# A change to a kernel

A Trainium2 kernel in raw Bass for eight cores. Each change is traced through the code before it is run; then its result is given, and at the end why.

## The inputs

From the reference program:

~~~python
D_MODEL = 1024
BATCH = 1
SEQ = 2048
DEPTH = 1
MIX_WIDTH = D_MODEL
ATTN_WIDTH = MIX_WIDTH // 2
POOL_WIDTH = MIX_WIDTH - ATTN_WIDTH
DIFF_HEADS = 4
DIFF_HEAD_DIM = ATTN_WIDTH // (2 * DIFF_HEADS)
DIFF_V_DIM = 2 * DIFF_HEAD_DIM
POOL_WINDOWS = (2, 4, 8, 16)
POOL_GROUPS = len(POOL_WINDOWS)
POOL_GROUP_DIM = POOL_WIDTH // POOL_GROUPS
MEM_LEN = 256
CROSS_HEADS = 4
CROSS_HEAD_DIM = D_MODEL // CROSS_HEADS
D_FF = 4 * D_MODEL
ROPE_THETA = 10000.0
EPS = 1e-6
Q_BLOCK = 128
NEG_INF = -1e30
IN_COLS = 3 * ATTN_WIDTH + POOL_WIDTH
kernel_name = 'hymba_diffattn_pool_crossmem_layer'
_drawn_inputs = setup_inputs
def setup_inputs(seed: int = 0) -> dict:
    key = jax.random.key(seed)
    ks = jax.random.split(key, 24)
    L, D = DEPTH, D_MODEL
    return {
        'x': jax.random.normal(ks[0], (BATCH, SEQ, D), jnp.float32),
        'mem': jax.random.normal(ks[1], (BATCH, MEM_LEN, D), jnp.float32),
        'norm_mix_pre': _gain(ks[2], (L, D)),
        'w_in': _nrm(ks[3], (L, D, IN_COLS), D),
        'lambda_q1': 0.1 * jax.random.normal(ks[4], (L, DIFF_HEAD_DIM), jnp.float32),
        'lambda_k1': 0.1 * jax.random.normal(ks[5], (L, DIFF_HEAD_DIM), jnp.float32),
        'lambda_q2': 0.1 * jax.random.normal(ks[6], (L, DIFF_HEAD_DIM), jnp.float32),
        'lambda_k2': 0.1 * jax.random.normal(ks[7], (L, DIFF_HEAD_DIM), jnp.float32),
        'subln_gain': _gain(ks[8], (L, DIFF_V_DIM)),
        'pool_w': _nrm(ks[9], (L, POOL_GROUPS, POOL_GROUP_DIM, POOL_GROUP_DIM), POOL_GROUP_DIM),
        'pool_scale': 1.0 + 0.1 * jax.random.normal(ks[10], (L, POOL_WIDTH), jnp.float32),
        'w_out': _nrm(ks[11], (L, MIX_WIDTH, D), MIX_WIDTH),
        'norm_mix_post': _gain(ks[12], (L, D)),
        'norm_cross_pre': _gain(ks[13], (L, D)),
        'norm_mem': _gain(ks[14], (L, D)),
        'w_cq': _nrm(ks[15], (L, D, D), D),
        'w_ckv': _nrm(ks[16], (L, D, 2 * D), D),
        'w_co': _nrm(ks[17], (L, D, D), D),
        'norm_cross_post': _gain(ks[18], (L, D)),
        'norm_mlp_pre': _gain(ks[19], (L, D)),
        'w_up': _nrm(ks[20], (L, D, D_FF), D),
        'w_down': _nrm(ks[21], (L, D_FF, D), D_FF),
        'norm_mlp_post': _gain(ks[22], (L, D)),
    }
def setup_inputs(seed=0):
    import zlib
    import numpy as np
    out = dict(_drawn_inputs(seed))
    spreads = {}
    factors = {'lambda_k1': 3.617,
     'lambda_q2': 3.838,
     'subln_gain': 5.472,
     'norm_mix_post': 3.946,
     'norm_cross_pre': 4.543,
     'norm_mem': 3.268,
     'norm_cross_post': 47.537,
     'norm_mlp_pre': 56.551,
     'norm_mlp_post': 85.33}
    for name, (base, spread) in spreads.items():
        noise = np.random.default_rng([zlib.crc32(name.encode()), seed]).standard_normal(out[name].shape)
        drawn = base * np.exp(spread * noise) if base else spread * noise
        out[name] = __import__('jax').numpy.asarray(drawn.astype(out[name].dtype))
    for name, factor in factors.items():
        out[name] = (out[name] * factor).astype(out[name].dtype)
    return out
~~~

## The kernel

This version passes the check below. Parts that the changes do not touch are left out, as marked.

~~~python
from contextlib import ExitStack
import math
import numpy as np
import concourse.bass as bass
from concourse import mybir
F32 = mybir.dt.float32
F32R = mybir.dt.float32r
ALU = mybir.AluOpType
ACT = mybir.ActivationFunctionType
AX = mybir.AxisListType
CORES = 8
P = 128
D = 1024
S = 2048
KD = D // P
TILES = S // P
X_HALVES = (slice(0, KD // 2), slice(KD // 2, KD))
HEADS = 4
HD = 64
# ... lines 20 to 28 left out
CHD = D // CH
MEM = 256
MT = MEM // P
FF = 4 * D
EPS = 1e-6
LAM_INIT = 0.8 - 0.6 * math.exp(-0.3 * 0)
BANK = 512
TOK = 2 * P
UNIT = 2048
W_K, W_V, W_Q, W_U = range(4)
Q_AFTER, U_AFTER = 2, 4
ROTATIONS = [("k", t) for t in range(Q_AFTER + 1)] + [("q", 0), ("q", 1)] + [("k", t) for t in range(Q_AFTER + 1, TILES)]
ROTATION = {what: n for n, what in enumerate(ROTATIONS)}
MIX_ORDER = (2, 3, 0, 1)
FFU = FF // 256
STEPS = ([("ck", h) for h in range(CH)] + [("mix", n) for n in MIX_ORDER] + [("cv", 0), ("cv", 1)]
         + [("cq", h) for h in range(CH)] + [("cv", 2), ("cv", 3)] + [("co", n) for n in range(KD // 2)] + [("up", 0)]
         + [s for i in range(1, FFU) for s in (("up", i), ("down", i - 1))] + [("down", FFU - 1)])
AT = {step: s for s, step in enumerate(STEPS)}
# ... lines 48 to 62 left out
ROW = {row: i for i, row in enumerate(ROWS)}
# ... lines 64 to 71 left out
VS = {step: n for n, step in enumerate(VALUE_STEPS)}
# ... lines 73 to 85 left out
def gap_after(t, what):
    g = 2 * (t - FIRST_GAP) - (1 if what == W_K else 0)
    if g < 0:
        return None, None, None
    h, c = g // 2, g % 2
    row = (h, 0, c) if h < HEADS else None
    moved = (h - 1, 0, c) if 1 <= h <= HEADS else None
# ... lines 93 to 98 stand in the diff
STAT = {what: n for n, what in enumerate(SQUARES)}
STATS = len(SQUARES)
NORM_STAT = STAT["mix_z", 0]
def product(pe, out, w_hi, w_lo, x_hi, x_lo, start, stop):
# ... lines 103 to 117 left out
def build(nc, a, out):
    with ExitStack() as stack:
        def sb(name, shape, dtype=F32):
            return stack.enter_context(nc.sbuf_tensor(name, shape, dtype))
        def sem(name):
            return stack.enter_context(nc.semaphore(name))
        sizes = (16384, 8192, 16384, 13824)
        first = (nc.sbuf_base + 31) // 32 * 32
        KEYS, VALUES, WORK, SIDE = (first + 4 * sum(sizes[:n]) for n in range(4))
        sb("regions", [P, sum(sizes)])
        def place(name, region, at, *shape, dtype=F32):
            return shaped(nc.alloc_sbuf_tensor_at(name, [P, int(np.prod(shape))], dtype, offset=region + 4 * at)[:, :], shape)
        def w_place(part, what, k):
            at = {"hi": 0, "lo": BANK}[part]
            if what in (W_K, W_V):
                return place(f"w_{part}{what}_{k}", WORK, (what * KD + k) * 2 * BANK + at, BANK, dtype=F32R)
            return place(f"w_{part}{what}_{k}", KEYS, k * S + S // 2 + at, BANK, dtype=F32R)
        w_hi, w_lo = ([[w_place(part, what, k) for k in range(KD)] for what in range(4)] for part in ("hi", "lo"))
        keys_raw = place("keys_raw", KEYS, 0, COMPS, S)
        w_raw = [keys_raw[:, :, S // 2 if what == W_V else S // 4:][:, :, :BANK] for what in range(4)]
        own_hi = place("own_hi", VALUES, 3584, KD, OWN, dtype=F32R)
        own_lo = place("own_lo", VALUES, 3584 + KD * OWN, KD, OWN, dtype=F32R)
        own_raw = place("own_raw", VALUES, 3584 - KD * OWN, KD, OWN)
        own_rows = place("own_rows", SIDE, 7680, 3, D)
        kst = place("kst", KEYS, 0, COMPS, TILES, P, dtype=F32R)
        v_all = place("v_all", VALUES, 0, TILES, AW)
        x_raw = place("x_raw", SIDE, 0, KD, P)
        x_raw_1 = place("x_raw_1", VALUES, 0, KD, P)
        x_raw_2 = place("x_raw_2", SIDE, 9728, KD, P)
        x_at = (2048, 4096, 7680)
        x_hi = [place(f"x_hi{b}", SIDE, at, KD, P, dtype=F32R) for b, at in enumerate(x_at)]
        x_lo = [place(f"x_lo{b}", SIDE, at + 1024, KD, P, dtype=F32R) for b, at in enumerate(x_at)]
        x_row = place("x_row", SIDE, 1024, D)
        rotated = [place(f"rotated{b}", SIDE, 6144 + BANK * b, COMPS, HD) for b in range(2)]
# ... lines 152 to 163 left out
        u_a, u_b = (in_keys(f"u_{n}", c, 0, GROUPS, 2, SPAN) for c, n in enumerate("ab"))
# ... lines 165 to 169 left out
        pw_hi = in_keys("pw_hi", 6, BANK, GROUPS, P, dtype=F32R)
        pw_lo = in_keys("pw_lo", 7, 0, GROUPS, P, dtype=F32R)
        mem_diag = place("mem_diag", VALUES, 7936, 2, P)
        mem_rstd_b = place("mem_rstd_b", VALUES, 7680, MEM)
        o_n = [place(f"o_n{r}", SIDE, at, AW) for r, at in enumerate((7168, 8704))]
# ... lines 175 to 178 left out
        e0_b = [place(f"e0_b{b}", region, 0, 4, BANK) for b, region in enumerate((WORK, SIDE))]
        e1_b = place("e1_b", WORK, 2048, 4, BANK)
        aT_b = [place(f"aT_b{s}", SIDE, 6144 + BANK * s, 4, P) for s in range(2)]
# ... lines 182 to 184 left out
        raws = [place(f"raws{s}", *at, UNIT) for s, at in
                enumerate(((WORK, 8192), (WORK, 10240), (SIDE, 4096), (SIDE, 2048)))]
        ring_place = ((KEYS, 8192), (KEYS, 12288), (WORK, 0), (WORK, 12288), (WORK, 4096), (SIDE, 2048))
        ring_hi = [place(f"ring_hi{s}", region, at, UNIT, dtype=F32R) for s, (region, at) in enumerate(ring_place)]
        ring_lo = [place(f"ring_lo{s}", region, at + UNIT, UNIT, dtype=F32R)
                   for s, (region, at) in enumerate(ring_place)]
        ckT_hi = place("ckT_hi", KEYS, 0, KD, MEM, dtype=F32R)
        ckT_lo = place("ckT_lo", KEYS, 2048, KD, MEM, dtype=F32R)
        cv_hi = place("cv_hi", KEYS, 4096, MT, D, dtype=F32R)
        cv_lo = place("cv_lo", KEYS, 6144, MT, D, dtype=F32R)
# ... lines 195 to 201 left out
        oT_hi = place("oT_hi", VALUES, 0, HEADS, TOK, dtype=F32R)
        oT_lo = place("oT_lo", VALUES, 1024, HEADS, TOK, dtype=F32R)
        probs = place("probs", VALUES, 2048, 2, D)
        cqT_hi = place("cqT_hi", VALUES, 4096, KD, TOK, dtype=F32R)
        cqT_lo = place("cqT_lo", VALUES, 6144, KD, TOK, dtype=F32R)
        hT = place("hT", SIDE, 9728, KD, 2, TOK, dtype=F32R)
        hT_hi, hT_lo = hT[:, :, 0], hT[:, :, 1]
        coT_hi, coT_lo = hT_hi, hT_lo
        pT_hi = place("pT_hi", SIDE, 0, KD, TOK, dtype=F32R)
        pT_lo = place("pT_lo", SIDE, 2048, KD, TOK, dtype=F32R)
        gain_cross_post = place("gain_cross_post", SIDE, 6144, D)
# ... lines 213 to 218 stand in the diff
        up_part = [place(f"up_part{s}", VALUES, BANK * s, 2, TOK) for s in range(2)]
        up_sum = [place(f"up_sum{s}", VALUES, 2560 + BANK * s, 2, TOK) for s in range(2)]
        up_rows = place("up_rows", VALUES, 2048, BANK)
        squared = [place(f"squared{s}", VALUES, 1024 + BANK * s, 2, TOK) for s in range(2)]
        mask_then_gain = sb("mask_then_gain", [P, D])
# ... lines 224 to 241 left out
        rstd = sb("rstd", [P, STATS])
        rstd2 = sb("mlp_rstd2", [P, 2])
        root_scale = sb("mlp_root_scale", [P, 2])
# ... lines 245 to 247 left out
        ps = stack.enter_context(nc.psum_tensor("banks", [P, 8, BANK], F32))
# ... lines 249 to 257 left out
        ms_done, eps_done, rstd_done = sem("ms_done"), sem("eps_done"), sem("rstd_done")
# ... lines 259 to 281 left out
        ring_hi_done, ring_lo_done, step_mm, half_mm = (sem("ring_hi_done"), sem("ring_lo_done"), sem("step_mm"),
                                                        sem("half_mm"))
# ... lines 284 to 288 left out
        half_squared, half_eps_done, z_scaled, x_new = (sem("half_squared"), sem("half_eps_done"), sem("z_scaled"),
                                                       sem("x_new"))
# ... lines 291 to 293 left out
            sem("probs_done"))
        pT_mm, pT_hi_done, pT_lo_done = sem("pT_mm"), sem("pT_hi_done"), sem("pT_lo_done")
        coT_mm, coT_hi_done, coT_lo_done = sem("coT_mm"), sem("coT_hi_done"), sem("coT_lo_done")
        up_rows_mm, up_rows_copied = sem("up_rows_mm"), sem("up_rows_copied")
        up_copied, summed = sem("up_copied"), sem("summed")
# ... lines 299 to 305 stand in the diff
        def k_bank(t):
            return {1: 5, 2: 3, TILES - 2: 3, TILES - 1: 4}.get(t, 0)
        def x_buffer(t):
            return 2 if t in (HEAD - 1, TILES - 1) else t % 2
        def v_bank(t):
            return 4 if t == 1 else 1
        WIDE_BANK = {"mix": (0, 4), "co": (6, 0), "down": (2, 4)}
# ... lines 313 to 323 left out
        def tall_bank(kind, n):
            return ps[:, TALL_BANK[kind][n % 4]]
        XT = [(norm, r, bank, range(sum(XT_SIZES[norm][r][:n]), sum(XT_SIZES[norm][r][:n + 1])))
              for norm in range(2) for r, banks in enumerate(XT_BANK[norm]) for n, bank in enumerate(banks)]
        def xt_groups(norm, tile):
            return [(n, bank, ks) for n, (m, r, bank, ks) in enumerate(XT) if (m, r) == (norm, tile)]
# ... lines 330 to 342 left out
        with nc.Block() as block:
            @block.sync
            def _(sp):
                def w_load(what):
                    if what > W_V:
                        sp.wait_ge(w_lo_done, KD * (W_K + 1 if what == W_Q else W_Q + 1))
                    for n in range(KD // 2):
                        ks = slice(2 * n, 2 * n + 2)
# ... lines 351 to 364 left out
                def row_load(what):
                    n = KEY_ROWS.index(what)
                    if n:
                        sp.wait_ge(ms_done, STAT[KEY_ROWS[n - 1]] + 1)
# ... lines 369 to 388 left out
                for n in range(4):
                    ks = slice(2 * n, 2 * n + 2)
# ... lines 391 to 407 left out
                for n, name in enumerate(("lambda_q1", "lambda_k1", "lambda_q2", "lambda_k2")):
                    sp.dma_start(lam_in[:, n], a[name].partition_broadcast(P)).then_inc(lam_in_done, 16)
                sp.dma_start(sub_gain[:], a["subln_gain"].partition_broadcast(P)).then_inc(lam_in_done, 16)
                for t in range(4, TILES):
# ... lines 412 to 421 left out
                    if ("mem", t - MEM_AFTER) in STAT:
                        row_load(("mem", t - MEM_AFTER))
                sp.wait_ge(x_lo_done, 2 * TILES)
                sp.wait_ge(ms_done, NORM_STAT)
# ... lines 426 to 450 left out
                sp.dma_start(x_own, a["own_x"].rearrange("(t p) n -> p t n", p=P)).then_inc(x_own_in, 16)
                for j in range(9, AT["up", 0]):
                    unit_load(j)
                sp.wait_ge(step_mm, AT["cv", 2] + 1)
# ... lines 455 to 466 stand in the diff
                pool.memset(eps_c[:], EPS).then_inc(const_done, 1)
                pool.wait_ge(const_done, 3)
                def inverse_rms(n, rows=P):
                    pool.wait_ge(ms_done, n + 1)
                    col = slice(n, n + 1)
                    pool.tensor_tensor(mean_eps[:rows, col], mean_sq[:rows, col], eps_c[:rows], ALU.add
                                       ).then_inc(eps_done, 1)
                    pool.wait_ge(eps_done, n + 1)
                    pool.tensor_tensor(rstd[:rows, col], mean_eps[:rows, col], minus_half[:rows, 0:1], ALU.pow
                                       ).then_inc(rstd_done, 1)
                for n in range(NORM_STAT):
                    inverse_rms(n, 2 * HALO if n == STAT["own", 2] else P)
                    if n == STAT["own", 2]:
# ... lines 480 to 487 left out
                def inverse_rms_halves(norm, r, nth):
                    n, m = STAT[norm, r], 2 * nth + r
                    col, first_half = slice(n, n + 1), half_sq[:, m:m + 1]
                    pool.wait_ge(half_squared, m + 1)
                    pool.tensor_tensor(first_half, first_half, eps_c[:], ALU.add).then_inc(half_eps_done, 1)
                    pool.wait_ge(half_eps_done, m + 1)
                    pool.wait_ge(ms_done, n + 1)
                    pool.tensor_tensor(mean_eps[:, col], mean_sq[:, col], first_half, ALU.add).then_inc(eps_done, 1)
                    pool.wait_ge(eps_done, n + 1)
                    pool.tensor_tensor(rstd[:, col], mean_eps[:, col], minus_half[:, 0:1], ALU.pow).then_inc(rstd_done, 1)
                for nth, (z, x) in enumerate((("mix_z", "mix_x"), ("co_z", "co_x"))):
                    for r in range(2):
                        inverse_rms_halves(z, r, nth)
                    for r in range(2):
                        inverse_rms(STAT[x, r])
                pool.wait_ge(rstd_done, STAT["co_x", 1] + 1)
                rows_rstd = rstd[:, STAT["co_x", 0]:STAT["co_x", 1] + 1]
                pool.tensor_tensor(rstd2[:], rows_rstd, rows_rstd, ALU.mult).then_inc(power_done, 1)
                pool.wait_ge(power_done, 1)
# ... lines 507 to 512 stand in the diff
                    for k in ks:
                        if what == W_K:
                            act.wait_ge(first_w_in[k], 16)
                        elif k % 2 == 0:
# ... lines 517 to 521 left out
                        act.activation(w_hi[what][k], w_raw[what][:, k], ACT.Copy, scale=gain_mix_pre[:, k:k + 1]
                                       ).then_inc(w_hi_done, 1)
                def own_split(n):
                    ks = slice(2 * n, 2 * n + 2)
                    act.wait_ge(own_in[n], 16)
                    act.activation(own_hi[:, ks], own_raw[:, ks], ACT.Copy).then_inc(own_hi_done, 1)
                def square(n, source, junk, rows=P):
                    act.activation(junk, source, ACT.Square, scale=D ** -0.5, accum_out=mean_sq[:rows, n:n + 1]
                                   ).then_inc(ms_done, 1)
                def row_square(what):
                    act.wait_ge(x_row_in, 16 * (KEY_ROWS.index(what) + 1))
                    square(STAT[what], x_row, x_row)
                def x_split_half(t, n):
                    ks = X_HALVES[n]
                    act.activation(x_hi[x_buffer(t)][:, ks], raw_rows(t)[:, ks], ACT.Copy).then_inc(x_hi_done, 1)
# ... lines 537 to 544 left out
                def q_high(r):
                    act.wait_ge(qT_mm, r + 1)
                    act.wait_ge(ms_done, STAT["own", 2] + 1)
                    for c in range(2):
                        source = by_block(ps[c * HD:(c + 1) * HD, Q_BANK[r]])
                        for half in (c, 1 - c):
                            done = act.activation(q1[r][half * HD:(half + 1) * HD, c], source,
                                                  ACT.Copy, scale=HD ** -0.5)
                    done.then_inc(q_hi_done, 1)
                def k_high(t):
                    act.wait_ge(kT_mm, t + 1)
                    for c in range(2):
                        part = slice(c * HD, (c + 1) * HD)
                        done = act.activation(kst[part, c:COMPS:2, t], by_block(ps[part, 2]), ACT.Copy)
                    done.then_inc(k_hi_done, 1)
                def value_copy(step):
# ... lines 561 to 564 left out
                    act.activation(aT(step), by_block(ps[:, AT_BANK]), ACT.Copy).then_inc(aT_copied, 1)
# ... lines 566 to 582 left out
                def v_copy(t):
                    act.wait_ge(v_mm, t + 1)
                    stat = STAT["key", t]
                    act.wait_ge(rstd_done, stat + 1)
                    act.activation(v_all[:, t], ps[:, v_bank(t)], ACT.Copy, scale=rstd[:, stat:stat + 1]).then_inc(v_copied, 1)
                def m_high(n):
                    ks = slice(n * 4, n * 4 + 4)
                    act.wait_ge(m_normed, n * 4 + 4)
                    act.wait_ge(k_mm, TILES)
                    act.activation(mT_hi[:, ks], mem_raw[:, ks], ACT.Copy).then_inc(mT_hi_done, 1)
# ... lines 593 to 603 left out
                def o_copy(h):
                    act.wait_ge(value_mm, VS[h, 1, 3] + 1)
                    act.activation(o_n[1][:, h * VD:(h + 1) * VD], ps[:, O_BANK, :VD], ACT.Copy).then_inc(o_copied, 1)
                    act.wait_ge(o_copied, h + 2)
                    o_squares(1, h)
                def tall_high(kind, n, dst, done, scale=1.0):
                    act.wait_ge(step_mm, AT[kind, n] + 1)
                    act.activation(dst, tall_bank(kind, n), ACT.Copy, scale=scale).then_inc(done, 1)
                def split(j):
# ... lines 613 to 624 left out
                    act.activation(ring_hi[ring_slot(j)], raws[raw_slot(j)], ACT.Copy).then_inc(ring_hi_done, 1)
                act.wait_ge(const_done, 1)
                act.activation(minus_half[:], ones[:, :HEADS], ACT.Copy, scale=-0.5).then_inc(const_done, 1)
# ... lines 628 to 644 left out
                for t in range(TAIL):
# ... lines 646 to 666 left out
                    if t == U_AFTER + 1:
                        act.wait_ge(spread_mm, 1)
                        act.activation(own_rstd_b, ps[:, SPREAD_BANK, :OWN], ACT.Copy).then_inc(spread_copied, 1)
# ... lines 670 to 684 left out
                    if t == U_AFTER + 2:
                        act.wait_ge(pool_in, 32)
                        act.activation(pw_hi, pw_raw, ACT.Copy).then_inc(pw_hi_done, 1)
                    if t == U_AFTER + 3:
                        act.wait_ge(pooled_step, 3)
                        act.activation(d_hi, pooled.rearrange("p g r n -> p g (r n)"), ACT.Copy).then_inc(d_hi_done, 1)
# ... lines 691 to 695 left out
                    if ("mem", t + 1 - MEM_AFTER) in STAT:
# ... lines 697 to 705 left out
                act.activation(mem_rstd_b, ps[:, AT_BANK, :MEM], ACT.Copy).then_inc(spread_copied, 1)
# ... lines 707 to 710 left out
                act.activation(o_n[0], ps[:, O_BANK], ACT.Copy).then_inc(o_copied, 1)
# ... lines 712 to 753 left out
                for r in range(2):
                    act.wait_ge(oT_mm, r + 1)
                    act.activation(oT_hi[:, :, r * P:(r + 1) * P], by_block(ps[:, OT_BANK[r]]), ACT.Copy
                                   ).then_inc(oT_hi_done, 1)
                def z_square(stat, r, kind, nth, junk, halves=(0, 1), scale=D ** -0.5):
                    for half in halves:
                        act.wait_ge(half_mm, 4 * nth + 2 * r + half + 1)
                        n, m = STAT[stat, r], 2 * nth + r
                        total = mean_sq[:, n:n + 1] if half else half_sq[:, m:m + 1]
                        act.activation(junk[:, r, half * BANK:(half + 1) * BANK], ps[:, WIDE_BANK[kind][r] + half],
                                       ACT.Square, scale=scale, accum_out=total).then_inc(ms_done if half else half_squared, 1)
                def x_squares(stat, norms, junk):
                    for r in range(2):
                        act.wait_ge(x_new, 4 * norms + 2 * r + 2)
                        square(STAT[stat, r], x_own[:, r], junk[:, r])
                def hT_high(norm, r, gain):
                    for n, bank, ks in xt_groups(norm, r):
                        act.wait_ge(xT_mm, n + 1)
                        for i, k in enumerate(ks):
                            done = act.activation(hT_hi[:, k, r * P:(r + 1) * P], ps[:, bank, i * P:(i + 1) * P], ACT.Copy,
                                                  scale=gain[:, k:k + 1])
                        done.then_inc(hT_hi_done, 1)
                def cv_high(half, m):
# ... lines 777 to 780 left out
                    act.activation(cv_hi[:, m, half * BANK:(half + 1) * BANK], ps[:, CV_BANK[half][m]], ACT.Copy
                                   ).then_inc(cv_hi_done, 1)
                def pT_high(r):
                    for j in range(2):
                        act.wait_ge(pT_mm, 2 * r + j + 1)
# ... lines 786 to 794 stand in the diff
                split(11)
                split(12)
                cv_high(0, 0)
                cv_high(0, 1)
                x_squares("mix_x", 0, z_mix)
# ... lines 800 to 803 left out
                for r in range(2):
                    act.wait_ge(cross_shifted, r + 1)
                    stat = STAT["mix_x", r]
                    for h in range(CH):
                        act.activation(probs[:, r, h * MEM:(h + 1) * MEM],
                                       ps[:, 2 * r + h // 2, h % 2 * MEM:(h % 2 + 1) * MEM], ACT.Exp,
                                       bias=cross_shift[:, r, h:h + 1], scale=rstd[:, stat:stat + 1],
# ... lines 811 to 813 left out
                pT_high(1)
                cv_high(1, 1)
                split(18)
                for n in range(4):
                    act.wait_ge(coT_mm, n + 1)
# ... lines 819 to 828 stand in the diff
                act.activation(up_rows, ps[:, UP_ROWS_BANK], ACT.Copy).then_inc(up_rows_copied, 1)
                for s in range(AT["up", 0], len(STEPS)):
                    kind, n = STEPS[s]
                    if kind == "up":
                        act.wait_ge(step_mm, s + 1)
                        if n >= 3:
                            act.wait_ge(summed, n - 2)
                        if n == 0:
                            act.activation(up_sum[0], up_banks(0)[:, 0].rearrange("p (d s) -> p d s", d=2), ACT.Copy
                                           ).then_inc(up_copied, 1)
                        else:
                            act.activation(up_part[n % 2], up_banks(n)[:, :, :TOK], ACT.Copy).then_inc(up_copied, 1)
                        act.wait_ge(sq_done, n + 1)
                        if n >= 4:
                            act.wait_ge(step_mm, AT["down", n - 4] + 1)
                        act.activation(act_hi[n % 4], squared[n % 2], ACT.Copy).then_inc(act_hi_done, 1)
                        if n == 0:
                            split(AT["up", 2])
                        if n == 4:
                            x_squares("co_x", 1, z_own)
                    if s + RING < len(STEPS):
# ... lines 850 to 856 stand in the diff
                    for k in ks:
                        dve.wait_ge(w_hi_done, KD * what + k + 1)
                        dve.scalar_tensor_tensor(w_lo[what][k], w_raw[what][:, k], gain_mix_pre[:, k:k + 1],
                                                 f32(w_hi[what][k]), ALU.mult, ALU.subtract).then_inc(w_lo_done, 1)
                def own_low(n):
                    ks = slice(2 * n, 2 * n + 2)
# ... lines 863 to 873 left out
                def rotate(n, bank, stat, cos_t, sin_t):
                    source = ps[:, bank].rearrange("p (c d) -> p c d", d=HD)
                    scale, half = rstd[:, stat:stat + 1], HD // 2
                    dve.wait_ge(rstd_done, stat + 1)
                    if n >= 2:
                        kind, before = ROTATIONS[n - 2]
                        dve.wait_ge(kT_mm if kind == "k" else qT_mm, before + 1)
                    dve.scalar_tensor_tensor(rotated[n % 2], source, scale,
# ... lines 882 to 885 left out
                    dve.scalar_tensor_tensor(rope_b[:, :, :half], source[:, :, half:], scale,
                                             sin_t[:, :half].unsqueeze(1).to_broadcast([P, COMPS, half]),
                                             ALU.mult, ALU.mult).then_inc(rope_step, 1)
                    dve.scalar_tensor_tensor(rope_b[:, :, half:], source[:, :, :half], scale,
# ... lines 890 to 892 left out
                    dve.tensor_tensor(rotated[n % 2], rotated[n % 2], rope_b, ALU.add).then_inc(rope_done, 1)
                def q_low(r):
                    dve.wait_ge(q_hi_done, r + 1)
                    dve.wait_ge(q2_zeroed, 2)
                    for c in range(2):
                        part = slice(c * HD, (c + 1) * HD)
# ... lines 899 to 901 left out
                def k_low(t):
                    dve.wait_ge(k_hi_done, t + 1)
                    for c in range(2):
                        part, other = slice(c * HD, (c + 1) * HD), slice((1 - c) * HD, (2 - c) * HD)
# ... lines 906 to 915 left out
                def window_sums():
                    dve.wait_ge(u_scaled, 1)
                    dve.tensor_copy(pooled, u_a[:, :, :, HALO:]).then_inc(window_step, 1)
                    for g, w in enumerate(WINDOWS):
# ... lines 920 to 922 left out
                        dve.tensor_tensor(target[:, g:, :, w - 1:], source[:, g:, :, w - 1:],
                                          source[:, g:, :, w - 1 - half:SPAN - half], ALU.add).then_inc(window_step, 1)
                def pool_means():
                    dve.wait_ge(window_step, GROUPS + 1)
                    dve.wait_ge(pool_in, 32)
                    for n, buffer in enumerate((u_b, u_a)):
# ... lines 929 to 933 left out
                    for n, buffer in enumerate((u_b, u_a)):
# ... lines 935 to 938 left out
                def diagonal(target, stat, rows=P):
                    dve.wait_ge(rstd_done, stat + 1)
                    dve.tensor_scalar(target, ident[:rows, :rows], rstd[:rows, stat:stat + 1], None, ALU.mult
                                      ).then_inc(diag_done, 1)
                def row_max(row, ns=None):
# ... lines 944 to 946 left out
                    for n in ns or range(n_chunks):
# ... lines 948 to 952 left out
                        else:
                            dve.tensor_tensor_reduce(scores, scores, mask[:, m * BANK:(m + 1) * BANK], op0=ALU.add,
                                                     op1=ALU.max, scale=1.0, scalar=-3e38,
# ... lines 956 to 961 left out
                def combine(h, r):
# ... lines 963 to 972 left out
                    for n in range(0, CHUNKS[r], 2):
                        mine = e_pair(e0(h, r), r, n)
                        dve.scalar_tensor_tensor(mine, e_pair(e1(r), r, n), factor[:, r, h:h + 1], mine,
                                                 ALU.mult, ALU.add).then_inc(combined, 1)
# ... lines 977 to 994 left out
                def o_mean_square(r, heads, at):
# ... lines 996 to 999 left out
                    dve.scalar_tensor_tensor(o_mean[:, r, heads], o_sq[:, r, heads], 1.0 / VD, o_eps[:, r, heads],
                                             ALU.mult, ALU.add).then_inc(o_mean_step, 1)
# ... lines 1002 to 1020 left out
                for t in range(TAIL):
# ... lines 1022 to 1059 left out
                    if t == 5:
# ... lines 1061 to 1064 left out
                        dve.tensor_reduce(lam_dot[:], lam_prod, AX.X, ALU.add).then_inc(lam_step, 1)
# ... lines 1066 to 1069 left out
                    if t == 6:
# ... lines 1071 to 1073 left out
                        dve.tensor_scalar(minus_lam[:], minus_lam[:], -LAM_INIT, None, ALU.add).then_inc(lam_step, 1)
# ... lines 1075 to 1079 left out
                def mem_low(n):
                    ks = slice(n * 4, n * 4 + 4)
# ... lines 1082 to 1087 left out
                for n in range(MT):
                    diagonal(mem_diag[:, n], STAT["mem", n])
# ... lines 1090 to 1108 left out
                def tall_low(kind, n, dst, hi, hi_done, done, scale=1.0):
                    dve.wait_ge(hi_done, n + 1)
                    dve.scalar_tensor_tensor(dst, tall_bank(kind, n).rearrange("p (d s) -> p d s", d=2), scale, f32(hi),
# ... lines 1112 to 1136 left out
                    low(n + 1)
                low(7)
                for r in range(2):
                    dve.wait_ge(oT_hi_done, r + 1)
# ... lines 1141 to 1161 stand in the diff
                    for n, bank, ks in xt_groups(norm, r):
                        dve.wait_ge(hT_hi_done, n + 1)
                        for i, k in enumerate(ks):
                            at = (slice(None), k, slice(r * P, (r + 1) * P))
                            done = dve.scalar_tensor_tensor(hT_lo[at], ps[:, bank, i * P:(i + 1) * P], gain[:, k:k + 1],
                                                            f32(hT_hi[at]), ALU.mult, ALU.subtract)
                        done.then_inc(hT_lo_done, 1)
                def cv_low(half, m):
                    dve.wait_ge(cv_hi_done, MT * half + m + 1)
                    cols = slice(half * BANK, (half + 1) * BANK)
                    dve.tensor_tensor(cv_lo[:, m, cols], ps[:, CV_BANK[half][m]], f32(cv_hi[:, m, cols]), ALU.subtract
                                      ).then_inc(cv_lo_done, 1)
                def pT_low(r):
                    for j in range(2):
                        dve.wait_ge(pT_hi_done, 2 * r + j + 1)
                        at = (slice(None), slice(4 * j, 4 * j + 4), slice(r * P, (r + 1) * P))
# ... lines 1178 to 1182 left out
                for r in range(2):
                    add_normed(r, 0, "mix", "mix_z", gain_mix_post, z_mix)
# ... lines 1185 to 1198 left out
                for r in range(2):
                    stat = STAT["mix_x", r]
# ... lines 1201 to 1204 left out
                    dve.wait_ge(rstd_done, stat + 1)
                    dve.tensor_scalar(cross_shift[:, r], cross_max[:, r], rstd[:, stat:stat + 1], None, ALU.mult
# ... lines 1207 to 1226 left out
                for r in range(2):
                    add_normed(r, 1, "co", "co_z", gain_cross_post, z_own, between=AT["up", 1] if r else None)
                    hT_low(1, r, gain_mlp_pre)
                low(AT["down", 0])
                for s in range(AT["up", 0], len(STEPS)):
                    kind, n = STEPS[s]
                    if kind == "up":
# ... lines 1234 to 1236 left out
                        if n:
                            dve.tensor_tensor(up_sum[n % 2], up_banks(n)[:, :, TOK:], up_part[n % 2], ALU.add
# ... lines 1239 to 1245 left out
                    if s == AT["up", 0]:
                        low(AT["up", 2])
                    if s + RING < len(STEPS):
                        low(s + RING)
# ... lines 1250 to 1256 stand in the diff
                    for k in ks:
                        if what == W_K and k % (KD // 2) == 0:
                            pe.wait_ge(x_lo_done, x_half(t, 2 * k // KD))
                        if t == 0:
# ... lines 1261 to 1275 left out
                def queries():
                    for k in range(KD):
                        pe.wait_ge(own_lo_done, k // 2 + 1)
                        pe.wait_ge(w_lo_done, KD * W_Q + k + 1)
                        for r in range(2):
                            rows = slice(r * SPAN + HALO, (r + 1) * SPAN)
# ... lines 1282 to 1284 left out
                def pool_input():
                    pe.wait_ge(q_lo_done, 2)
                    for k in range(KD):
                        pe.wait_ge(w_lo_done, KD * W_U + k + 1)
                        for g in range(GROUPS):
                            cols = slice(g * P, (g + 1) * P)
                            last = product(pe, ps[:, U_BANK[g], :OWN], w_hi[W_U][k][:, cols], w_lo[W_U][k][:, cols],
# ... lines 1292 to 1428 left out
                def tall(kind, n, x_hi, x_lo):
                    hi, lo = unit(AT[kind, n], KD)
                    for i in range(2):
                        cols = slice(i * P, (i + 1) * P)
# ... lines 1433 to 1436 left out
                def wide_half(kind, n, r, half, x_hi, x_lo, k0, start, stop):
                    hi, lo = unit(AT[kind, n], 2)
                    rows, cols = slice(r * P, (r + 1) * P), slice(half * BANK, (half + 1) * BANK)
# ... lines 1440 to 1450 left out
                def close(kind, units, steps, operands):
                    for r, n, half in steps:
                        last = wide_half(kind, n, r, half, *operands(n), False, n == units[-1])
                        if n == units[-1]:
                            last.then_inc(half_mm, 1)
                        elif r and half:
                            last.then_inc(step_mm, 1)
                def transpose_rows(norm, r, count_unit=False):
                    for _, bank, ks in xt_groups(norm, r):
                        pe.wait_ge(x_new, 4 * norm + 2 * r + ks[-1] // 4 + 1)
# ... lines 1461 to 1544 left out
                for n in range(4):
                    pe.wait_ge(cv_lo_done, MT * (n // 2 + 1))
                    for i in range(2):
                        k = 2 * n + i
                        cols = slice(k * P, (k + 1) * P)
# ... lines 1550 to 1581 left out
                def up(n):
                    hi, lo = unit(AT["up", n], KD)
                    for i in range(2):
                        cols = slice(i * P, (i + 1) * P)
# ... lines 1586 to 1596 left out
                for s in range(AT["up", 1], len(STEPS) - 2):
                    kind, n = STEPS[s]
# ... lines 1599 to 1632 left out
def kernel(**inputs):
# ... lines 1634 to 1639 left out
    x, cols = w["x"], {W_Q: 0, W_K: 1, W_V: 2, W_U: 3}
# ... lines 1641 to 1655 left out
    for core in range(CORES):
# ... lines 1657 to 1678 left out
~~~

## The check

Each version is built for the chip and then run in the instruction-level simulator with its race detector on. The run must end, and the outputs must be finite and agree with the reference within bounds. A version can fail by a data race, a semaphore race, a deadlock, NaN or inf, wrong values, a read of memory that it has not written, or a refusal by the build. The simulator fills memory that was never written with NaN and refuses most reads of bytes that still belong to an earlier tile.

## Change 1, to the kernel above

~~~diff
--- before.py
+++ after.py
@@ -93,6 +93,7 @@
     used = (h - 1, 0, 0) if c and 1 <= h <= HEADS else (h - 2, 0, 1) if not c and 2 <= h <= HEADS + 1 else None
     return row, moved, used
 MEM_AFTER = 10
+LAST_PIECES = (slice(0, 512), slice(512, 768), slice(768, 1024))
 KEY_ROWS = [w for t in range(TILES) for w in ([("key", t)] + ([("mem", t - MEM_AFTER)] if 0 <= t - MEM_AFTER < MT else []))]
 SQUARES = (KEY_ROWS[:Q_AFTER + 1] + [("own", n) for n in range(3)] + KEY_ROWS[Q_AFTER + 1:]
            + [(norm, r) for norm in ("mix_z", "mix_x", "co_z", "co_x", "mlp_z") for r in range(2)])
@@ -213,6 +214,7 @@
         gain_mlp_post = place("gain_mlp_post", KEYS, 2048, D)
         x_own = place("x_own", SIDE, 7680, 2, D)
         z_mix = place("z_mix", SIDE, 0, 2, D)
+        z_junk = place("z_junk", VALUES, 2048, 2, D)
         z_own = place("z_own", KEYS, 0, 2, D)
         act_hi = [place(f"act_hi{s}", VALUES, 4096 + 1024 * s, 2, TOK, dtype=F32R) for s in range(4)]
         act_lo = [place(f"act_lo{s}", VALUES, 4096 + 1024 * s + 512, 2, TOK, dtype=F32R) for s in range(4)]
@@ -299,7 +301,8 @@
         sq_done, act_hi_done, act_lo_done = ( sem("sq_done"), sem("act_hi_done"),
                                                         sem("act_lo_done"))
         power_done = sem("power_done")
-        stored = sem("stored")
+        stored, stored_by_act, last_scaled, last_added = (sem("stored"), sem("stored_by_act"), sem("last_scaled"),
+                                                               sem("last_added"))
         U_BANK = (3, 4, 5, 6)
         Q_BANK = (6, 7)
         SPREAD_BANK = 7
@@ -455,12 +458,16 @@
                 sp.dma_start(gain_mlp_post, a["norm_mlp_post"].partition_broadcast(P)).then_inc(mlp_gain_in, 16)
                 for j in range(AT["up", 0], len(STEPS)):
                     unit_load(j)
-                for r in range(2):
-                    for half in range(2):
-                        cols = slice(half * BANK, (half + 1) * BANK)
-                        sp.wait_ge(x_new, 8 + 2 * r + half + 1)
-                        sp.dma_start(out[r * P:(r + 1) * P, cols], x_own[:, r, cols]).then_inc(stored, 16)
+                for half in range(2):
+                    cols = slice(half * BANK, (half + 1) * BANK)
+                    sp.wait_ge(x_new, 8 + half + 1)
+                    sp.dma_start(out[:P, cols], x_own[:, 0, cols]).then_inc(stored, 16)
+                sp.wait_ge(x_new, 11)
+                sp.dma_start(out[P:, LAST_PIECES[0]], x_own[:, 1, LAST_PIECES[0]]).then_inc(stored, 16)
+                sp.wait_ge(last_added, 1)
+                sp.dma_start(out[P:, LAST_PIECES[2]], x_own[:, 1, LAST_PIECES[2]]).then_inc(stored, 16)
                 sp.wait_ge(stored, 64)
+                sp.wait_ge(stored_by_act, 16)
             @block.gpsimd
             def _(pool):
                 pool.memset(ones[:], 1.0).then_inc(const_done, 1)
@@ -507,6 +514,9 @@
                 pool.tensor_scalar(root_scale[:], rstd2[:], D ** -0.5, None, ALU.mult).then_inc(power_done, 1)
                 for r in range(2):
                     inverse_rms_halves("mlp_z", r, 2)
+                pool.wait_ge(last_scaled, 1)
+                piece = x_own[:, 1, LAST_PIECES[2]]
+                pool.tensor_tensor(piece, piece, z_own[:, 1, LAST_PIECES[2]], ALU.add).then_inc(last_added, 1)
             @block.scalar
             def _(act):
                 def w_split(what, ks=range(KD)):
@@ -786,9 +796,9 @@
                         act.activation(pT_hi[:, 4 * j:4 * j + 4, r * P:(r + 1) * P], by_block(ps[:, PT_BANK[r][j]]), ACT.Copy
                                        ).then_inc(pT_hi_done, 1)
                 split(8)
-                z_square("mix_z", 0, "mix", 0, z_mix)
+                z_square("mix_z", 0, "mix", 0, z_junk)
                 split(9)
-                z_square("mix_z", 1, "mix", 0, z_mix)
+                z_square("mix_z", 1, "mix", 0, z_junk)
                 split(10)
                 for r in range(2):
                     hT_high(0, r, gain_cross_pre)
@@ -819,10 +829,10 @@
                     act.activation(coT_hi[:, 2 * n:2 * n + 2], ps[:, COT_BANK[n]], ACT.Copy).then_inc(coT_hi_done, 1)
                 split(19)
                 split(20)
-                z_square("co_z", 0, "co", 1, z_own)
+                z_square("co_z", 0, "co", 1, z_mix)
                 split(21)
                 hT_high(1, 0, gain_mlp_pre)
-                z_square("co_z", 1, "co", 1, z_own)
+                z_square("co_z", 1, "co", 1, z_mix)
                 hT_high(1, 1, gain_mlp_pre)
                 split(22)
                 act.wait_ge(up_rows_mm, 1)
@@ -850,7 +860,14 @@
                         split(s + RING)
                 act.wait_ge(power_done, 2)
                 for r in range(2):
-                    z_square("mlp_z", r, "down", 2, z_own, scale=root_scale[:, r:r + 1])
+                    z_square("mlp_z", r, "down", 2, z_mix, scale=root_scale[:, r:r + 1])
+                piece = z_own[:, 1, LAST_PIECES[2]]
+                act.wait_ge(z_scaled, 12)
+                act.wait_ge(rstd_done, STAT["mlp_z", 1] + 1)
+                act.activation(piece, piece, ACT.Copy, scale=rstd[:, STAT["mlp_z", 1]:STAT["mlp_z", 1] + 1]
+                               ).then_inc(last_scaled, 1)
+                act.wait_ge(x_new, 12)
+                act.dma_start(out[P:, LAST_PIECES[1]], x_own[:, 1, LAST_PIECES[1]]).then_inc(stored_by_act, 16)
             @block.vector
             def _(dve):
                 def w_low(what, ks=range(KD)):
@@ -1141,21 +1158,18 @@
                     rows = slice(r * P, (r + 1) * P)
                     dve.tensor_tensor(oT_lo[:, :, rows], by_block(ps[:, OT_BANK[r]]), f32(oT_hi[:, :, rows]), ALU.subtract
                                       ).then_inc(oT_lo_done, 1)
-                def add_normed(r, nth, kind, norm, gain, z, scale=1.0, between=None):
+                def add_normed(r, nth, kind, norm, gain, z, scale=1.0, between=None, last=False):
                     stat = STAT[norm, r]
                     halves = [slice(half * BANK, (half + 1) * BANK) for half in range(2)]
                     for half, cols in enumerate(halves):
-                        if half:
-                            dve.wait_ge(ms_done, stat + 1)
-                        else:
-                            dve.wait_ge(half_squared, 2 * nth + r + 1)
+                        dve.wait_ge(half_mm, 4 * nth + 2 * r + half + 1)
                         dve.scalar_tensor_tensor(z[:, r, cols], ps[:, WIDE_BANK[kind][r] + half], scale, gain[:, cols],
                                                  ALU.mult, ALU.mult).then_inc(z_scaled, 1)
                         if between is not None and not half:
                             low(between)
                     dve.wait_ge(rstd_done, stat + 1)
-                    for half, cols in enumerate(halves):
-                        dve.wait_ge(z_scaled, 4 * nth + 2 * r + half + 1)
+                    dve.wait_ge(z_scaled, 4 * nth + 2 * r + 2)
+                    for cols in LAST_PIECES[:2] if last else halves:
                         dve.scalar_tensor_tensor(x_own[:, r, cols], z[:, r, cols], rstd[:, stat:stat + 1], x_own[:, r, cols],
                                                  ALU.mult, ALU.add).then_inc(x_new, 1)
                 def hT_low(norm, r, gain):
@@ -1250,7 +1264,7 @@
                 dve.wait_ge(mlp_gain_in, 16)
                 dve.wait_ge(power_done, 1)
                 for r in range(2):
-                    add_normed(r, 2, "down", "mlp_z", gain_mlp_post, z_own, rstd2[:, r:r + 1])
+                    add_normed(r, 2, "down", "mlp_z", gain_mlp_post, z_own, rstd2[:, r:r + 1], last=(r == 1))
             @block.tensor
             def _(pe):
                 def project(t, what, bank, done, ks=range(KD)):
~~~

### Trace

1. The hunks in order.
- `LAST_PIECES` cuts a row of 1024 into 0:512, 512:768 and 768:1024.
- `z_junk` is placed at VALUES 2048, 2×D, the bytes of `probs`.
- Semaphores `stored_by_act`, `last_scaled` and `last_added` are added.
- sync stores the r=0 halves and pieces 0 and 2 of r=1; its waits are `x_new` 9, 10, 11, `last_added` 1, `stored` 64 and `stored_by_act` 16.
- gpsimd adds piece 2 of `z_own` into `x_own`.
- Square junk moves: mix_z to `z_junk`, co_z and mlp_z to `z_mix`.
- scalar scales piece 2 of `z_own` by rstd, and stores piece 1.
- `add_normed` waits on `half_mm` in place of `half_squared`/`ms_done`, has one `z_scaled` wait, and takes a `last` option.

2. Store counts. `x_new` stands at 8 after the mix and co calls (2 norms × 2 rows × 2 halves). The last norm gives 9 and 10 for r=0, then 11 for `x_own[:,1,0:512]` and 12 for 512:768. sync waits for 9, 10, 11, and scalar waits for 12 before its DMA of 512:768. `stored` gets four DMAs × 16 = 64, and `stored_by_act` gets 16. Columns 0:512, 512:768 and 768:1024 cover r=1 once each.

3. The last piece. `z_scaled` has increments 9 to 12 for mlp; 12 is the write of `z_own[:,1,512:1024]`. scalar does `act.wait_ge(z_scaled, 12)` and waits for `rstd_done` at `STAT["mlp_z",1]+1`, then rescales 768:1024 in place. vector reads only 0:768 of z with `LAST_PIECES[:2]`, so the bytes are disjoint. gpsimd waits for `last_scaled` and adds into `x_own[:,1,768:1024]`. The earlier vector write there was covered by scalar's `x_new` 8 wait in `x_squares("co_x", 1, z_own)`, which precedes `last_scaled`. Operands are fp32 in SBUF, which gpsimd may read. The result is (z·rstd)+x, as before.

4. Is there a cycle? gpsimd issues both `inverse_rms_halves("mlp_z", r, 2)` before waiting for `last_scaled`; those need scalar's squares, which scalar issues before waiting for `z_scaled` 12. vector reaches `z_scaled` 12 after r=0's `rstd_done`, which gpsimd can produce from the r=0 squares. scalar's r=1 squares depend on `half_mm` 11 and 12 and on `power_done` 2, which gpsimd raises before both. Nothing waits backwards, so the tail drains.

5. `z_scaled` index. The old waits were 4nth+2r+1 and +2; the new one is 4nth+2r+2 before both reads. For nth=0, r=0 it is 2; for nth=1, r=1 it is 8; for nth=2, r=1 it is 12. The stronger wait covers each half.

6. Junk in `z_junk`, VALUES 2048..4096. Does live data sit there at mix time? `v_all` spans VALUES 0..8192 and is consumed by the value products, whose results feed `oT_hi`, and mix consumes `oT_hi`; `half_mm` 1 therefore follows those reads. `oT_hi` and `oT_lo` end at 2048 and `cqT_hi` starts at 4096. `probs` is written later by the same scalar engine, after `cross_shifted`, which depends on mix rstd and so on `ms_done`. Memory-side operands written while `v_all` was live cannot share these bytes.

7. Junk in `z_mix`, SIDE 0..2048, for co. `pT_hi` occupies exactly that. Its last readers are the products behind `coT_mm`, and scalar waited for `coT_mm` before `coT_hi`; the co result depends on them. mlp junk over co junk is ordered through rstd, `x_new` and the wait in `x_squares("co_x", ...)`. Ring slots and raws printed in SIDE start at 2048 or above.

8. vector now writes `z_own` earlier. For co, KEYS 0..2048 was `ckT_hi`; the cross scores preceded probs and co, so its reads are over. For mlp, scalar's co_x junk in `z_own` is ordered by `dve.wait_ge(power_done, 1)`: gpsimd raised that after `rstd_done` of co_x, which needed `ms_done`. SBUF is in order.

9. PSUM reads in `add_normed`. Before, vector waited for `half_squared` or `ms_done`, each raised by scalar's square of the same bank. Now vector has
`dve.wait_ge(half_mm, 4 * nth + 2 * r + half + 1)` and then reads `ps[:, WIDE_BANK[kind][r] + half]`. scalar has `act.wait_ge(half_mm, 4 * nth + 2 * r + half + 1)` and reads `ps[:, WIDE_BANK[kind][r] + half]` with `ACT.Square`. For mix, r=0, half=0, both wait for 1 and both read all 128 partitions × 512 columns of bank 0. For half=1 it is value 2 and bank 1; for r=1, banks 4 and 5. For co the banks are 6, 7, 0, 1; for down 2, 3, 4, 5.

10. Does another line order the pair? vector's `rstd_done` wait comes after its two PSUM reads, so it does not. scalar does not wait for `z_scaled` before any square. `split(8)` and `split(9)` sit in front on scalar, but they are not a semaphore between the two reads, and `z_square` for half 0 and 1 issue back to back. Nothing orders them in either direction for all twelve pairs.

11. Is read against read harmful? The Trainium skill's PSUM page says two different engines on one bank × quadrant at once collide, with ScalarE read against VectorE read included, and that readers then mostly get wrong data. Here all four quadrants coincide. The printed splits elsewhere keep an order: `hT_low` waits for `hT_hi_done`, `cv_low` for `cv_hi_done`, `pT_low` for `pT_hi_done`. Whether the detector flags two reads of a bank is not shown by any printed line; that is the open point.

12. A side effect: `z_scaled` no longer implies that the square finished. `x_new` still does, through rstd. A tensor instruction that reuses banks 0, 1, 4 or 5 behind `z_scaled` alone would race with the square; the bank-release waits are in left-out lines, so nothing rests on this.

13. Weighing. The tail, the counts and the SBUF aliases close. The removed waits leave scalar and vector unordered on one PSUM bank from the first mix half, bank 0. That is the earliest and only fault found, a bank conflict. If the check does not treat a pair of reads as a conflict, the version would pass. The forecast is a data race, with real doubt.

Verdict before the run: it fails with a data race (chance of passing: 42 in 100).

### Result

The version failed with a data race.

~~~text
PsumBankConflict: PSUM bank conflict (core 0): Activation READ(banks) and the earlier DVE READ(banks) both use PSUM bank 0, partitions 0-31, and nothing orders them: the earlier instruction is DVE instruction #385 and engine Activation is only synchronized with DVE instructions through #383.
Prior Instruction I-2254 : DVE TensorScalarPtr wait:S[half_mm]>=1 out=[dt.float32@z_mix_197_set:[[2048, 128], [1, 512]]] in=[dt.float32@banks_set:[[4096, 128], [1, 512]], 1, dt.float32@mask_then_gain_set:[[1024, 128], [1, 512]]] op0=AluOpType.mult reverse0=False op1=AluOpType.mult reverse1=False apply_transpose=False is_tensor_scalar_addr=False is_scalar_tensor_tensor=True is_tensor_tensor_scan=False negate_second_output=False  update:S[z_scaled]++1
Current Instruction I-1209 : ACT Activation wait:S[half_mm]>=1 out=[dt.float32@z_junk_198_set:[[2048, 128], [1, 512]], dt.float32@half_sq_set:[[6, 128], [1, 1]]] in=[dt.float32@banks_set:[[4096, 128], [1, 512]], 0, 0.03125, 0] func=ActivationFunctionType.Square  update:S[half_squared]++1
~~~

## Trying a fix

Steps 9 to 11 found this fault: I-2254, vector's scaling, and I-1209, scalar's square, both wait for `half_mm` 1 and read PSUM bank 0. Vector needs its old waits back in all twelve halves; putting vector second keeps the squares, which rstd needs, in front.

~~~diff
--- before.py
+++ after.py
@@ -1163,5 +1163,8 @@
                     halves = [slice(half * BANK, (half + 1) * BANK) for half in range(2)]
                     for half, cols in enumerate(halves):
-                        dve.wait_ge(half_mm, 4 * nth + 2 * r + half + 1)
+                        if half:
+                            dve.wait_ge(ms_done, stat + 1)
+                        else:
+                            dve.wait_ge(half_squared, 2 * nth + r + 1)
                         dve.scalar_tensor_tensor(z[:, r, cols], ps[:, WIDE_BANK[kind][r] + half], scale, gain[:, cols],
                                                  ALU.mult, ALU.mult).then_inc(z_scaled, 1)
~~~

Each square raises `half_squared` or `ms_done` on completion, so vector's read of the same bank follows it, and `z_scaled` again implies a finished square. No square waits for vector's scaling of its own row, so no cycle appears. The split last row, its counts and the junk moves stay. The remaining risk is a left-out reader of VALUES 2048 to 4096 under `z_junk`, or a hidden fault in the new tail. Chance of passing: 88 in 100.

The patched version passed the check.

The run confirms that restoring the two waits orders both reads of each bank and that the one `z_scaled` wait, the junk moves and the split last row pass with them; it was not run on a chip. The patch cures the fault. It gives up one part of the change: vector's scaling of a half no longer overlaps scalar's square of it. Making scalar's square wait for vector's read was not tried.

## Why change 1 failed

Before the change, vector's waits on `half_squared` and `ms_done` protected these reads, because the square itself raises those semaphores on completion. The deciding rule comes from the message and the Trainium skill's PSUM page alike: two engines on one bank and quadrant with nothing to order them conflict, two reads included. By that page a chip would raise the collision error and mostly return wrong data to the readers when the two overlap.

The trace in hindsight. The cause was reached in steps 9 and 10. The result settles the doubt of steps 11 and 13: the checker does flag two reads of a bank.

Step 12's remark on `z_scaled` and `x_new` holds for the failing version. Step 10's "all twelve pairs" holds too: three norms, two rows and two halves give 12.

Step 6's claim that the reads of `v_all` are over by then, and those of steps 7 and 8 on the products that release `pT_hi` and `ckT_hi`, rested on left-out lines. The patched version keeps the junk moves and passes, though with vector's writes of z again behind the squares. Step 12 left its bank-release doubt open; the patched version removes it, since `z_scaled` again implies a finished square.

To carry over. When a wait on another engine's completion is replaced by a wait on the common producer, check whether both engines then access the same PSUM bank and quadrant with nothing else to order them; two unordered reads conflict as well.
